# A change to a kernel

A Trainium2 kernel in Tile. Each change is traced through the code before it is run; then its result is given, and at the end why.

## The inputs

From the reference program:

~~~python
D_MODEL = 1024
BATCH = 1
SEQ = 512
DEPTH = 1
GRID_W = 64
CTX_LEN = 256
N_ADA = 6
HG_HEADS = 8
HG_DK = 128
HG_DV = 128
HG_CHUNK = 64
CONV_CH = 1024
CONV_K = 31
ATT_HEADS = 8
ATT_KV_HEADS = 4
ATT_GROUP = ATT_HEADS // ATT_KV_HEADS
HEAD_DIM = 128
ROPE_THETA = 10000.0
Q_BLOCK = 128
PEER_HEADS = 8
PEER_NKEYS = 128
PEER_EXPERTS = PEER_NKEYS * PEER_NKEYS
PEER_DQ = 256
PEER_TOPK = 16
PEER_BLOCK = 128
N_BRANCH = 3
EPS = 1e-6
ALPHA = (2 * DEPTH) ** 0.25
BETA = (8 * DEPTH) ** -0.25
IN_SPLITS = (
    ('hg_q', HG_HEADS * HG_DK),
    ('hg_f_fwd', HG_HEADS * HG_DK),
    ('hg_f_bwd', HG_HEADS * HG_DK),
    ('hg_i', HG_HEADS * HG_DV),
    ('hg_g', HG_HEADS * HG_DV),
    ('conv_glu', 2 * CONV_CH),
    ('att_q', ATT_HEADS * HEAD_DIM),
    ('att_k', ATT_KV_HEADS * HEAD_DIM),
    ('att_v', ATT_KV_HEADS * HEAD_DIM),
    ('merge_gate', N_BRANCH * D_MODEL),
)
IN_WIDTH = sum(w for _, w in IN_SPLITS)
_first_inputs = setup_inputs
~~~

The reference program's inputs, by name, type and shape:

~~~text
x: float32 [1, 512, 1024]
c: float32 [1, 1024]
ctx: float32 [1, 256, 1024]
c_ctx: float32 [1024]
w_ada: float32 [1, 1024, 6144]
b_ada: float32 [1, 6144]
w_in: float32 [1, 1024, 12288]
hg_lb_logits: float32 [1, 2, 1024]
hg_norm_g: float32 [1, 128]
w_hg_o: float32 [1, 1024, 1024]
conv_dw: float32 [1, 31, 1024]
conv_b: float32 [1, 1024]
conv_ln_g: float32 [1, 1024]
conv_ln_b: float32 [1, 1024]
w_conv_o: float32 [1, 1024, 1024]
att_qn_g: float32 [1, 128]
att_kn_g: float32 [1, 128]
w_att_o: float32 [1, 1024, 1024]
w_out: float32 [1, 1024, 1024]
ln1_g: float32 [1, 1024]
ln1_b: float32 [1, 1024]
peer_wq: float32 [1, 1024, 2048]
peer_k1: float32 [1, 128, 128]
peer_k2: float32 [1, 128, 128]
peer_u: float32 [1, 16384, 1024]
peer_v: float32 [1, 16384, 1024]
ln2_g: float32 [1, 1024]
ln2_b: float32 [1, 1024]
~~~

## The kernel

This version passes the check below.

~~~python
from contextlib import ExitStack
import numpy as np
import concourse.bass as bass
import concourse.tile as tile
from concourse import mybir
from concourse.masks import make_identity
F32 = mybir.dt.float32
F32R = mybir.dt.float32r
I32 = mybir.dt.int32
U32 = mybir.dt.uint32
U8 = mybir.dt.uint8
BF16 = mybir.dt.bfloat16
F16 = mybir.dt.float16
GS = 2.0 ** 15
AF = mybir.ActivationFunctionType
ALU = mybir.AluOpType
AX = mybir.AxisListType
PSUM = bass.MemoryType.PSUM
T, TC, D, KT = 512, 256, 1024, 8
NB, NBC = T // 128, TC // 128
H = 8
NCAND = 50
TOPK = 16
EPS = 1e-6
ALPHA = 2 ** 0.25
TINY = float(np.finfo(np.float32).tiny)
LEVELS = (1, 2, 4, 8, 16, 32, 64)
Z_Q, Z_FF, Z_FB, Z_I, Z_G, Z_CA, Z_CG, Z_AQ, Z_AK, Z_AV, Z_MG = 0, 8, 16, 24, 32, 40, 48, 56, 64, 68, 72
def host_layout(inp):
    f = np.float32
    a = {k: np.asarray(v) for k, v in inp.items()}
    def cols(w, n):
        w = w.reshape(KT, 128, w.shape[-1] // n, n)
        return np.ascontiguousarray(w.transpose(2, 1, 0, 3))
    def part(v):
        return np.ascontiguousarray(v.reshape(-1, 128).T)
    o = {}
    o['xT'] = np.ascontiguousarray(a['x'][0].T.reshape(KT, 128, T).transpose(1, 0, 2))
    o['cT'] = np.ascontiguousarray(a['ctx'][0].T.reshape(KT, 128, TC).transpose(1, 0, 2))
    o['x'] = np.ascontiguousarray(a['x'][0].reshape(NB, 128, D))
    o['cc'] = np.ascontiguousarray(np.stack([a['c'][0].reshape(KT, 128).T, a['c_ctx'].reshape(KT, 128).T], -1))
    o['w_ada'] = cols(a['w_ada'][0], 512)
    o['b_ada'] = part(a['b_ada'][0])
    o['b_row'] = np.ascontiguousarray(a['b_ada'])
    o['w_in'] = cols(a['w_in'][0], 128)
    o['lbl'] = np.ascontiguousarray(a['hg_lb_logits'][0].reshape(2, H, 128).transpose(2, 0, 1))
    o['hg_g'] = np.ascontiguousarray(a['hg_norm_g'].T)
    for n in ('w_hg_o', 'w_conv_o', 'w_att_o', 'w_out'):
        o[n] = cols(a[n][0], 128)
    o['dw'] = np.ascontiguousarray(a['conv_dw'][0].T.reshape(KT, 128, 31).transpose(1, 0, 2))
    o['cb'] = part(a['conv_b'][0])
    o['clg'] = part(a['conv_ln_g'][0])
    o['clb'] = part(a['conv_ln_b'][0])
    for n in ('att_qn_g', 'att_kn_g', 'ln1_g', 'ln1_b', 'ln2_g', 'ln2_b'):
        o[n] = np.ascontiguousarray(a[n])
    o['wq'] = cols(a['peer_wq'][0], 128)
    pu, pv = a['peer_u'][0].reshape(128, 128, KT, 128), a['peer_v'][0].reshape(128, 128, D)
    o['uT'] = np.ascontiguousarray(pu.transpose(1, 3, 2, 0)).reshape(128, 128, D)
    o['u'] = np.ascontiguousarray(a['peer_u'][0])
    o['v'] = np.ascontiguousarray(a['peer_v'][0])
    o['iota'] = np.broadcast_to(np.arange(128, dtype=f), (128, 128)).copy()
    o['k12T'] = np.ascontiguousarray(np.stack([a['peer_k1'][0].T, a['peer_k2'][0].T], 1))
    t = np.arange(T)
    row, col = (t // 64).astype(f), (t % 64).astype(f)
    inv = (10000.0 ** (-np.arange(32, dtype=f) / 32)).astype(f)
    ang = np.concatenate([row[:, None] * inv, col[:, None] * inv], -1).astype(f)
    cos = np.repeat(np.cos(ang), 2, -1).astype(f)
    sin = np.repeat(np.sin(ang), 2, -1).astype(f)
    sin[:, 0::2] *= -1
    o['cosT'] = np.ascontiguousarray(cos.T)
    o['sinT'] = np.ascontiguousarray(sin.T)
    d = np.arange(128)
    o['swap'] = (d[:, None] == (d ^ 1)[None]).astype(f)
    o['iotac'] = np.broadcast_to(np.repeat(np.arange(NCAND, dtype=f), TOPK), (128, NCAND * TOPK)).copy()
    s = np.arange(128)
    m = [((s[:, None] // (2 * h) == s[None] // (2 * h)) & (s[:, None] // h != s[None] // h)) for h in LEVELS]
    o['masks'] = np.ascontiguousarray(np.stack(m, 1).astype(f))
    return o
def body(tc, I, O):
    nc = tc.nc
    V, A, P, G = nc.vector, nc.scalar, nc.tensor, nc.gpsimd
    def dbg(name, src):
        if name in O:
            nc.sync.dma_start(O[name], src)
    def ap3(t, off, *dims):
        a = t[:]
        return bass.AP(tensor=a.tensor, offset=a.offset + off, ap=[list(a.ap[0])] + [list(d) for d in dims])
    def rowbc(src, n):
        return bass.AP(tensor=src.tensor, offset=src.offset, ap=[[0, 128], [1, n]])
    es = ExitStack()
    const = es.enter_context(tc.tile_pool(name="const", bufs=1))
    wes = ExitStack()
    wp = es.enter_context(tc.tile_pool(name="w", bufs=8))
    pmm = wes.enter_context(tc.tile_pool(name="pmm", bufs=3, space=PSUM))
    ident = const.tile([128, 128], F32, name="ident")
    make_identity(nc, ident)
    ones = const.tile([128, 1], F32, name="ones")
    V.memset(ones, 1.0)
    mhalf = const.tile([128, 8], F32, name="mhalf")
    V.memset(mhalf, -0.5)
    def wload(src, subs=(V, V)):
        raw = wp.tile([128, KT, 128], F32, name="wraw", bufs=3)
        nc.sync.dma_start(raw, src)
        his, los = [], []
        for i in range(2):
            r = raw[:, 4 * i:4 * i + 4, :]
            hi = wp.tile([128, 4, 128], F32R, name="whi")
            A.activation(hi, r, AF.Copy)
            lo = wp.tile([128, 4, 128], F32R, name="wlo")
            subs[i].tensor_sub(lo, r, hi.bitcast(F32))
            his.append(hi)
            los.append(lo)
        return his, los
    def split(hi, lo, src):
        A.activation(hi, src, AF.Copy)
        V.tensor_sub(lo, src, hi.bitcast(F32))
    def mm3(out, l, r, first, last):
        (lh, ll), (rh, rl) = l, r
        P.matmul(out, ll, rh, start=first, stop=False)
        P.matmul(out, lh, rl, start=False, stop=False)
        P.matmul(out, lh, rh, start=False, stop=last)
    def projT(out, w, x):
        for k in range(KT):
            mm3(out, [a[k // 4][:, k % 4, :] for a in w], [a[:, k, :] for a in x], k == 0, k == KT - 1)
    def pspow(out, ps, mul, tmp):
        V.tensor_scalar(tmp, ps, mul, EPS, op0=ALU.mult, op1=ALU.add)
        G.tensor_tensor(out, tmp, mhalf[:, :tmp.shape[-1]], op=ALU.pow)
    mod = const.tile([128, 48, 2], F32, name="mod")
    silc = const.tile([128, KT, 2], F32, name="silc")
    bada = const.tile([128, 48], F32, name="bada")
    cc = const.tile([128, KT, 2], F32, name="cc")
    nc.scalar.dma_start(cc, I['cc'])
    nc.scalar.dma_start(bada, I['b_ada'])
    A.activation(silc, cc, AF.Sigmoid)
    V.tensor_mul(silc, silc, cc)
    def ada(t, pool, names=("araw",), row="arow"):
        ps = pmm.tile([128, 512], F32, name="mm")
        for q_ in range(4):
            raw = pool.tile([128, 2, 512], F32, name=names[q_ % len(names)])
            nc.sync.dma_start(raw, I['w_ada'][t, :, q_ * 2:q_ * 2 + 2, :])
            for k in range(2):
                P.matmul(ps[:2, :], silc[:, q_ * 2 + k, :], raw[:, k, :], start=q_ + k == 0, stop=q_ * 2 + k == 7)
        row = pool.tile([128, 512], F32, name=row)
        V.tensor_copy(row[:2, :], ps[:2, :])
        pt = pmm.tile([128, 4, 2], F32, name="mm")
        for i in range(4):
            P.matmul(pt[:, i, :], row[:2, i * 128:(i + 1) * 128], ident[:2, :2], start=True, stop=True)
        V.tensor_tensor(mod[:, 4 * t:4 * t + 4, :], pt, bada[:, 4 * t:4 * t + 4, None].to_broadcast([128, 4, 2]), op=ALU.add)
    css = ExitStack()
    cst = css.enter_context(tc.tile_pool(name="cst", bufs=1))
    masks = cst.tile([128, 7, 128], U8, name="masks")
    hgn = cst.tile([128, 1], F32, name="hgn")
    nc.scalar.dma_start(hgn, I['hg_g'])
    dw = cst.tile([128, KT, 31], F32, name="dw")
    nc.scalar.dma_start(dw, I['dw'])
    chan = {}
    for n in ('cb', 'clg', 'clb'):
        chan[n] = cst.tile([128, KT], F32, name=n)
        nc.scalar.dma_start(chan[n], I[n])
    es1 = ExitStack()
    es2 = ExitStack()
    xp = es2.enter_context(tc.tile_pool(name="xp", bufs=1))
    xhl = [xp.tile([128, KT, T], F32R, name=n) for n in ("xh", "xl")]
    cxs = ExitStack()
    cx = cxs.enter_context(tc.tile_pool(name="cx", bufs=1))
    chl = [cx.tile([128, KT, TC], F32R, name=n) for n in ("ch", "cl")]
    hcs = ExitStack()
    hc = hcs.enter_context(tc.tile_pool(name="hc", bufs=1))
    og = hc.tile([128, H, T], F32, name="og")
    u = hc.tile([128, KT, T], F32, name="u")
    hs = ExitStack()
    hp = hs.enter_context(tc.tile_pool(name="hp", bufs=2))
    psc = hs.enter_context(tc.tile_pool(name="psc", bufs=2, space=PSUM))
    pms = hs.enter_context(tc.tile_pool(name="pms", bufs=3, space=PSUM))
    for t in range(4):
        ada(t, hp, ("F", "KS", "QP"), "sg")
    V.tensor_scalar(mod[:, 8:16, :], mod[:, 8:16, :], 1.0, None, op0=ALU.add)
    for src, hl, j, n in (('xT', xhl, 0, T), ('cT', chl, 1, TC)):
        for k in range(KT):
            raw = hp.tile([128, T], F32, name="sg")
            nc.scalar.dma_start(raw[:, :n], I[src][:, k, :])
            xm = hp.tile([128, T], F32, name="KM")
            V.tensor_scalar(xm[:, :n], raw[:, :n], mod[:, 8 + k, j:j + 1], mod[:, k, j:j + 1], op0=ALU.mult, op1=ALU.add)
            split(hl[0][:, k, :], hl[1][:, k, :], xm[:, :n])
    mf = hp.tile([128, 7, 128], F32, name="F")
    nc.scalar.dma_start(mf, I['masks'])
    V.tensor_copy(masks, mf)
    lbl = cst.tile([128, 2, H], F32, name="lbl")
    nc.scalar.dma_start(lbl, I['lbl'])
    lbe = cst.tile([128, 2, H], F32, name="lbe")
    V.tensor_sub(lbe, lbl, lbl)
    A.activation(lbe, lbe, AF.Exp)
    lbp = cst.tile([128, 2, H], F32, name="lbp")
    V.reciprocal(lbp, lbe)
    V.tensor_mul(lbp, lbp, lbe)
    lb = cst.tile([128, 2, H], F32, name="lb")
    V.tensor_sub(lb, lbp, lbp)
    omlb = cst.tile([128, 2, H], F32, name="omlb")
    V.tensor_scalar(omlb, lb, -1.0, 1.0, op0=ALU.mult, op1=ALU.add)
    def gates(ps, h, d, f, k, n):
        s = hp.tile([128, T], F32, name="sg")
        A.activation(s[:, :n], ps, AF.Sigmoid)
        V.tensor_scalar(f, s[:, :n], omlb[:, d, h:h + 1], lb[:, d, h:h + 1], op0=ALU.mult, op1=ALU.add)
        V.tensor_scalar(f, f, TINY, None, op0=ALU.max)
        s = hp.tile([128, T], F32, name="sg")
        A.activation(s[:, :n], ps, AF.Sigmoid, scale=-1.0)
        V.tensor_scalar(k, s[:, :n], omlb[:, d, h:h + 1], None, op0=ALU.mult)
    def head(h, Vx, Vc):
        wq, wf, wb, wg = [wload(I['w_in'][z + h]) for z in (Z_Q, Z_FF, Z_FB, Z_G)]
        F = hp.tile([128, 2, T], F32, name="F")
        KS = hp.tile([128, 2, T], F32, name="KS")
        QP = hp.tile([128, 2, T], F32, name="QP")
        KT_ = hp.tile([128, 6, 128], F32, name="KTt")
        S = hp.tile([128, 2, NB, 128], F32, name="S")
        for d, w in ((0, wf), (1, wb)):
            ps = pmm.tile([128, T], F32, name="mm")
            projT(ps[:, :TC], w, chl)
            fc = hp.tile([128, TC], F32, name="fc")
            kc = hp.tile([128, TC], F32, name="kc")
            gates(ps[:, :TC], h, d, fc, kc, TC)
            sc = hp.tile([128, TC + 1], F32, name="scan")
            if d == 0:
                V.memset(sc[:, TC:TC + 1], 1.0)
                V.tensor_tensor_scan(ap3(sc, TC - 1, [-1, TC]), ap3(fc, TC - 1, [-1, TC]), ap3(fc, TC - 1, [-1, TC]),
                                     initial=1.0, op0=ALU.mult, op1=ALU.bypass)
                V.tensor_mul(kc, kc, sc[:, 1:])
            else:
                V.memset(sc[:, 0:1], 1.0)
                V.tensor_tensor_scan(sc[:, 1:], fc, fc, initial=1.0, op0=ALU.mult, op1=ALU.bypass)
                V.tensor_mul(kc, kc, sc[:, :TC])
            pt = pms.tile([128, NBC, 128], F32, name="ms")
            for b in range(NBC):
                P.transpose(pt[:, b, :], kc[:, b * 128:(b + 1) * 128], ident)
            kt = hp.tile([128, NBC, 128], F32, name="kct")
            A.activation(kt, pt, AF.Copy)
            ps = pms.tile([128, 128], F32, name="ms")
            for b in range(NBC):
                P.matmul(ps, kt[:, b, :], Vc[:, b, :], start=b == 0, stop=b == NBC - 1)
            V.tensor_copy(S[:, d, 0 if d == 0 else NB - 1, :], ps)
        for d, w in ((0, wf), (1, wb)):
            ps = pmm.tile([128, T], F32, name="mm")
            projT(ps, w, xhl)
            gates(ps, h, d, F[:, d, :], KS[:, d, :], T)
        ps = pmm.tile([128, T], F32, name="mm")
        projT(ps, wq, xhl)
        s = hp.tile([128, T], F32, name="sg")
        A.activation(s, ps, AF.Sigmoid)
        q = hp.tile([128, T], F32, name="q", bufs=1)
        V.tensor_mul(q, ps, s)
        for d in range(2):
            V.tensor_mul(QP[:, d, :], q, F[:, d, :])
        scT = hp.tile([128, NB, 128], F32, name="scT")
        KM = hp.tile([128, T], F32, name="KM")
        V.tensor_add(KM, KS[:, 0, :], KS[:, 1, :])
        ps = psc.tile([128, NB, 128], F32, name="sc")
        for b in range(NB):
            P.matmul(ps[:, b, :], KM[:, b * 128:(b + 1) * 128], q[:, b * 128:(b + 1) * 128], start=True, stop=True)
        A.activation(scT, ps, AF.Copy)
        tot = F
        for li, w_ in enumerate(LEVELS):
            n = T // w_
            KM = hp.tile([128, T], F32, name="KM")
            km4 = KM[:].rearrange("p (b x i) -> p b x i", x=2, i=w_)
            A.activation(km4, ap3(KS, 0, [2 * w_, n // 2], [T + w_, 2], [1, w_]), AF.Copy)
            ps = psc.tile([128, NB, 128], F32, name="sc")
            for b in range(NB):
                P.matmul(ps[:, b, :], KM[:, b * 128:(b + 1) * 128],
                         ap3(QP, T + b * 128, [2 * w_, 64 // w_], [w_ - T, 2], [1, w_]), start=True, stop=True)
            V.copy_predicated(scT, masks[:, li:li + 1, :].to_broadcast([128, NB, 128]), ps)
            o = ap3(KS, 0, [T + w_, 2], [2 * w_, n // 2], [1, w_])
            V.tensor_tensor(o, o, ap3(tot, 1, [n - 1, 2], [2, n // 2], [0, w_]), op=ALU.mult)
            o = ap3(QP, w_, [T - w_, 2], [2 * w_, n // 2], [1, w_])
            V.tensor_tensor(o, o, ap3(tot, 0, [n + 1, 2], [2, n // 2], [0, w_]), op=ALU.mult)
            nt = hp.tile([128, 2, n // 2], F32, name=f"tot{w_}", bufs=1)
            V.tensor_tensor(nt, ap3(tot, 0, [n, 2], [2, n // 2]), ap3(tot, 1, [n, 2], [2, n // 2]), op=ALU.mult)
            tot = nt
        for d in range(2):
            pt = pms.tile([128, 3, 128], F32, name="ms")
            for j in range(3):
                b = j + d
                P.transpose(pt[:, j, :], KS[:, d, b * 128:(b + 1) * 128], ident)
            A.activation(KT_[:, 3 * d:3 * d + 3, :], pt, AF.Copy)
        for d in range(2):
            for j in range(3):
                b = j if d == 0 else 3 - j
                nb = b + 1 if d == 0 else b - 1
                ps = pms.tile([128, 128], F32, name="ms")
                P.matmul(ps, KT_[:, 3 * d + b - d, :], Vx[:, b, :], start=True, stop=True)
                V.scalar_tensor_tensor(S[:, d, nb, :], S[:, d, b, :], tot[:, d, b:b + 1], ps, op0=ALU.mult, op1=ALU.add)
        oT = pms.tile([128, NB, 128], F32, name="ms")
        for b in range(NB):
            P.matmul(oT[:, b, :], Vx[:, b, :], scT[:, b, :], start=True, stop=False)
            for d in range(2):
                P.matmul(oT[:, b, :], S[:, d, b, :], QP[:, d, b * 128:(b + 1) * 128], start=False, stop=d == 1)
        return oT, wg
    def head_out(h, oT, wg):
        sq = hp.tile([128, T], F32, name="sg")
        A.activation(sq, oT, AF.Square)
        st = pms.tile([128, NB], F32, name="ms")
        for b in range(NB):
            P.matmul(st[:, b:b + 1], sq[:, b * 128:(b + 1) * 128], ones, start=True, stop=True)
        t1 = hp.tile([128, NB], F32, name="st1")
        rs = hp.tile([128, NB], F32, name="st2")
        pspow(rs, st, 1.0 / 128, t1)
        ps = pmm.tile([128, T], F32, name="mm")
        projT(ps, wg, xhl)
        s = hp.tile([128, T], F32, name="sg")
        A.activation(s, ps, AF.Sigmoid)
        V.scalar_tensor_tensor(s, ps, hgn, s, op0=ALU.mult, op1=ALU.mult)
        V.tensor_mul(s, oT, s)
        bc = pms.tile([128, NB, 128], F32, name="ms")
        for b in range(NB):
            P.matmul(bc[:, b, :], rs[:, b:b + 1].to_broadcast([128, 128]), ident, start=True, stop=True)
        V.tensor_mul(og[:, h, :], s, bc)
    def conv(j):
        wg, wa = [wload(I['w_in'][z + j]) for z in (Z_CG, Z_CA)]
        ps = pmm.tile([128, T], F32, name="mm")
        projT(ps, wg, xhl)
        s = hp.tile([128, T], F32, name="sg")
        A.activation(s, ps, AF.Sigmoid)
        up = hp.tile([128, T + 30], F32, name="up")
        V.memset(up[:, :15], 0.0)
        V.memset(up[:, T + 15:], 0.0)
        ps = pmm.tile([128, T], F32, name="mm")
        projT(ps, wa, xhl)
        V.tensor_mul(up[:, 15:15 + T], ps, s)
        acc = u[:, j, :]
        V.tensor_scalar(acc, up[:, :T], dw[:, j, 0:1], chan['cb'][:, j:j + 1], op0=ALU.mult, op1=ALU.add)
        for i in range(1, 31):
            V.scalar_tensor_tensor(acc, up[:, i:i + T], dw[:, j, i:i + 1], acc, op0=ALU.mult, op1=ALU.add)
    for h in range(H):
        w = wload(I['w_in'][Z_I + h])
        Vt = []
        for x, n in ((xhl, NB), (chl, NBC)):
            ps = pmm.tile([128, T], F32, name="mm")
            projT(ps[:, :n * 128], w, x)
            iT = hp.tile([128, T], F32, name="sg")
            A.activation(iT[:, :n * 128], ps[:, :n * 128], AF.Copy)
            pt = pms.tile([128, n, 128], F32, name="ms")
            for b in range(n):
                P.transpose(pt[:, b, :], iT[:, b * 128:(b + 1) * 128], ident)
            v = hp.tile([128, n, 128], F32, name=f"V{n}")
            A.activation(v, pt, AF.Copy)
            Vt.append(v)
        st = head(h, *Vt)
        conv(h)
        head_out(h, *st)
    hs.close()
    dbg('og', og)
    dbg('u', u)
    mx = ExitStack()
    mixp = mx.enter_context(tc.tile_pool(name="mixp", bufs=1, side="right"))
    mix = mixp.tile([128, KT, T], F32, name="mix")
    def merge(i, ohl, wname, pool):
        for j in range(KT):
            w = wload(I['w_in'][Z_MG + 8 * i + j])
            ps = pmm.tile([128, T], F32, name="mm")
            projT(ps, w, xhl)
            s = pool.tile([128, T], F32, name="ms", bufs=2)
            A.activation(s, ps, AF.Sigmoid)
            w = wload(I[wname][j])
            ps = pmm.tile([128, T], F32, name="mm")
            projT(ps, w, ohl)
            if i == 0:
                V.tensor_mul(mix[:, j, :], ps, s)
            else:
                V.tensor_mul(s, ps, s)
                G.tensor_add(mix[:, j, :], mix[:, j, :], s)
    ms = ExitStack()
    mp = ms.enter_context(tc.tile_pool(name="mp", bufs=1))
    pst = ms.enter_context(tc.tile_pool(name="pst", bufs=2, space=PSUM))
    ohl = [mp.tile([128, KT, T], F32R, name=n) for n in ("ohi", "olo")]
    for j in range(KT):
        split(ohl[0][:, j, :], ohl[1][:, j, :], og[:, j, :])
    merge(0, ohl, 'w_hg_o', mp)
    def chan_mean(src, scale):
        st = pst.tile([128, NB], F32, name="st")
        for b in range(NB):
            for j in range(KT):
                P.matmul(st[:, b:b + 1], src[:, j, b * 128:(b + 1) * 128], ones, start=j == 0, stop=j == KT - 1)
        return st
    def bcast(cols):
        bc = pst.tile([128, NB, 128], F32, name="bc")
        for b in range(NB):
            P.matmul(bc[:, b, :], cols[:, b:b + 1].to_broadcast([128, 128]), ident, start=True, stop=True)
        return bc
    st = chan_mean(u, None)
    mu = mp.tile([128, NB], F32, name="mu")
    V.tensor_scalar(mu, st, 1.0 / D, None, op0=ALU.mult)
    bc = bcast(mu)
    sq = mp.tile([128, KT, T], F32, name="sq")
    for j in range(KT):
        V.tensor_sub(u[:, j, :], u[:, j, :], bc[:].rearrange("p b t -> p (b t)"))
        A.activation(sq[:, j, :], u[:, j, :], AF.Square)
    st = chan_mean(sq, None)
    t1 = mp.tile([128, NB], F32, name="lt")
    rs = mp.tile([128, NB], F32, name="lrs")
    pspow(rs, st, 1.0 / D, t1)
    bc = bcast(rs)
    ohl = [mp.tile([128, KT, T], F32R, name=n) for n in ("ohi", "olo")]
    for j in range(KT):
        uj = u[:, j, :]
        V.tensor_mul(uj, uj, bc[:].rearrange("p b t -> p (b t)"))
        V.tensor_scalar(uj, uj, chan['clg'][:, j:j + 1], chan['clb'][:, j:j + 1], op0=ALU.mult, op1=ALU.add)
        s = mp.tile([128, T], F32, name="ms", bufs=2)
        A.activation(s, uj, AF.Sigmoid)
        V.tensor_mul(uj, uj, s)
        split(ohl[0][:, j, :], ohl[1][:, j, :], uj)
    merge(1, ohl, 'w_conv_o', mp)
    ms.close()
    hcs.close()
    ats = ExitStack()
    ap_ = ats.enter_context(tc.tile_pool(name="ap", bufs=2))
    pss = ats.enter_context(tc.tile_pool(name="pss", bufs=1, space=PSUM))
    ppt = ats.enter_context(tc.tile_pool(name="ppt", bufs=2, space=PSUM))
    pm1 = ats.enter_context(tc.tile_pool(name="pm1", bufs=1, space=PSUM))
    cosT = ap_.tile([128, T], F32, name="cosT", bufs=1)
    sinT = ap_.tile([128, T], F32, name="sinT", bufs=1)
    swap = ap_.tile([128, 128], F32, name="swap", bufs=1)
    qng = ap_.tile([128, 2], F32, name="qng", bufs=1)
    for t_, n in ((cosT, 'cosT'), (sinT, 'sinT'), (swap, 'swap')):
        nc.scalar.dma_start(t_, I[n])
    nc.scalar.dma_start(qng[:, 0:1], I['att_qn_g'].rearrange("o d -> d o"))
    nc.scalar.dma_start(qng[:, 1:2], I['att_kn_g'].rearrange("o d -> d o"))
    ohl = [ap_.tile([128, KT, T], F32R, name=n, bufs=1) for n in ("ohi", "olo")]
    SC = 128 ** -0.5
    def stat(ps, n):
        sq = ap_.tile([128, T], F32, name="asq")
        A.activation(sq[:, :n * 128], ps[:, :n * 128], AF.Square)
        st = pm1.tile([128, NB], F32, name="m1")
        for b in range(n):
            P.matmul(st[:, b:b + 1], sq[:, b * 128:(b + 1) * 128], ones, start=True, stop=True)
        t1 = ap_.tile([128, NB], F32, name="at")
        rs = ap_.tile([128, NB], F32, name="ars")
        pspow(rs[:, :n], st[:, :n], 1.0 / 128, t1[:, :n])
        return rs
    def rope(out, zg):
        rot = pm1.tile([128, T], F32, name="m1")
        P.matmul(rot, swap, zg, start=True, stop=True)
        r = ap_.tile([128, T], F32, name="asq")
        V.tensor_mul(r, rot, sinT)
        V.tensor_mul(out, zg, cosT)
        V.tensor_add(out, out, r)
    def bcast1(cols, n):
        bc = pm1.tile([128, NB, 128], F32, name="m1")
        for b in range(n):
            P.matmul(bc[:, b, :], cols[:, b:b + 1].to_broadcast([128, 128]), ident, start=True, stop=True)
        return bc[:].rearrange("p b t -> p (b t)")
    NS = NB + NBC
    for g in range(4):
        wk, wv = wload(I['w_in'][Z_AK + g]), wload(I['w_in'][Z_AV + g])
        kT = ap_.tile([128, T + TC], F32, name="kT")
        Va = ap_.tile([128, NS, 128], F32, name="Va")
        for x, n, o_ in ((xhl, NB, 0), (chl, NBC, NB)):
            ps = pmm.tile([128, T], F32, name="mm")
            projT(ps[:, :n * 128], wk, x)
            zg = ap_.tile([128, T], F32, name="zg")
            A.activation(zg[:, :n * 128], ps[:, :n * 128], AF.Copy, scale=qng[:, 1:2])
            rs = stat(ps, n)
            k_ = kT[:, o_ * 128:(o_ + n) * 128]
            if n == NB:
                rope(k_, zg)
                V.tensor_mul(k_, k_, bcast1(rs, n))
            else:
                V.tensor_mul(k_, zg[:, :n * 128], bcast1(rs, n)[:, :n * 128])
            ps = pmm.tile([128, T], F32, name="mm")
            projT(ps[:, :n * 128], wv, x)
            vT = ap_.tile([128, T], F32, name="zg")
            A.activation(vT[:, :n * 128], ps[:, :n * 128], AF.Copy)
            pt = ppt.tile([128, NB, 128], F32, name="pt")
            for b in range(n):
                P.transpose(pt[:, b, :], vT[:, b * 128:(b + 1) * 128], ident)
            A.activation(Va[:, o_:o_ + n, :], pt[:, :n, :], AF.Copy)
        for h in (2 * g, 2 * g + 1):
            ada(4 + h, ap_)
            wq = wload(I['w_in'][Z_AQ + h])
            ps = pmm.tile([128, T], F32, name="mm")
            projT(ps, wq, xhl)
            zg = ap_.tile([128, T], F32, name="zg")
            A.activation(zg, ps, AF.Copy, scale=qng[:, 0:1])
            rs = stat(ps, NB)
            qT = ap_.tile([128, T], F32, name="qT")
            rope(qT, zg)
            V.tensor_scalar(rs, rs, SC, None, op0=ALU.mult)
            PT = ap_.tile([128, NS, T], F32, name="PT", bufs=1)
            for b in range(NB):
                S = pss.tile([128, T + TC], F32, name="S")
                P.matmul(S[:, :T], qT[:, b * 128:(b + 1) * 128], kT[:, :T], start=True, stop=True)
                P.matmul(S[:, T:], qT[:, b * 128:(b + 1) * 128], kT[:, T:], start=True, stop=True)
                m = ap_.tile([128, 1], F32, name="smax")
                V.tensor_reduce(m, S, axis=AX.X, op=ALU.max)
                V.tensor_scalar(m, m, rs[:, b:b + 1], -1.0, op0=ALU.mult, op1=ALU.mult)
                p_ = ap_.tile([128, T + TC], F32, name="P")
                sm = ap_.tile([128, 1], F32, name="ssum")
                A.activation(p_, S, AF.Exp, scale=rs[:, b:b + 1], bias=m, accum_out=sm)
                V.reciprocal(sm, sm)
                V.tensor_scalar(p_, p_, sm, None, op0=ALU.mult)
                for q_ in range(2):
                    pt = ppt.tile([128, 3, 128], F32, name="pt")
                    for j in range(3):
                        s_ = q_ * 3 + j
                        P.transpose(pt[:, j, :], p_[:, s_ * 128:(s_ + 1) * 128], ident)
                    o_ = PT[:, q_ * 3:q_ * 3 + 3, b * 128:(b + 1) * 128]
                    if q_:
                        V.tensor_copy(o_, pt)
                    else:
                        A.activation(o_, pt, AF.Copy)
            ps = pm1.tile([128, T], F32, name="m1")
            for s_ in range(NS):
                P.matmul(ps, Va[:, s_, :], PT[:, s_, :], start=s_ == 0, stop=s_ == NS - 1)
            split(ohl[0][:, h, :], ohl[1][:, h, :], ps)
    V.tensor_scalar(mod[:, 32:40, :], mod[:, 32:40, :], 1.0, None, op0=ALU.add)
    merge(2, ohl, 'w_att_o', ap_)
    ats.close()
    cxs.close()
    es2.close()
    css.close()
    dbg('mix', mix)
    ths = ExitStack()
    thp = ths.enter_context(tc.tile_pool(name="thp", bufs=1))
    thl = [thp.tile([128, KT, T], F32R, name=n) for n in ("th", "tl")]
    ops = ExitStack()
    op = ops.enter_context(tc.tile_pool(name="op", bufs=2))
    x1 = op.tile([128, NB, D], F32, name="x1", bufs=1)
    ptr = ops.enter_context(tc.tile_pool(name="ptr", bufs=3, space=PSUM))
    ohl = [op.tile([128, KT, T], F32R, name=n, bufs=1) for n in ("ohi", "olo")]
    for j in range(KT):
        split(ohl[0][:, j, :], ohl[1][:, j, :], mix[:, j, :])
    mx.close()
    x1p = es1.enter_context(tc.tile_pool(name="x1p", bufs=1, side="right"))
    thd = [x1p.tile([128, KT, T - 128], F32R, name=n) for n in ("thd", "tld")]
    ttok = x1p.tile([128, D], F32, name="ttok")
    x1d = tc.dram_tile([NB, 128, D], F32, name="x1d")
    lnr = [op.tile([128, D], F32, name=n, bufs=1) for n in ("l1g", "l1b")]
    nc.scalar.dma_start(lnr[0], rowbc(I['ln1_g'], D))
    nc.scalar.dma_start(lnr[1], rowbc(I['ln1_b'], D))
    for j in range(KT):
        w = wload(I['w_out'][j])
        ps = pmm.tile([128, T], F32, name="mm")
        projT(ps, w, ohl)
        xr = op.tile([128, T], F32, name="xr")
        nc.scalar.dma_start(xr, I['xT'][:, j, :])
        A.activation(xr, xr, AF.Copy, scale=ALPHA)
        y = op.tile([128, T], F32, name="y")
        V.scalar_tensor_tensor(y, ps, mod[:, 16 + j, 0:1], xr, op0=ALU.mult, op1=ALU.add)
        pt = ptr.tile([128, NB, 128], F32, name="pt")
        for b in range(NB):
            P.transpose(pt[:, b, :], y[:, b * 128:(b + 1) * 128], ident)
        A.activation(x1[:, :, j * 128:(j + 1) * 128], pt, AF.Copy)
    def layer_norm(xb, g_, b_, pool):
        st = pool.tile([128, 2, 6], F32, name="bst")
        for i in range(2):
            V.bn_stats(st[:, i, :], xb[:, i * 512:(i + 1) * 512])
        mv = pool.tile([128, 2], F32, name="bmv")
        V.bn_aggr(mv, st)
        rs = pool.tile([128, 1], F32, name="brs")
        pspow(rs, mv[:, 1:2], 1.0, mv[:, 1:2])
        V.tensor_scalar(xb, xb, mv[:, 0:1], rs, op0=ALU.subtract, op1=ALU.mult)
        V.tensor_mul(xb, xb, g_)
        V.tensor_add(xb, xb, b_)
    for b in range(NB):
        xb = x1[:, b, :]
        layer_norm(xb, lnr[0], lnr[1], op)
        nc.scalar.dma_start(x1d[b], xb)
        for q_ in range(2):
            pt = ptr.tile([128, NB, 128], F32, name="pt")
            for i in range(4):
                j = q_ * 4 + i
                P.transpose(pt[:, i, :], xb[:, j * 128:(j + 1) * 128], ident)
            tf = op.tile([128, 4, 128], F32, name="tf")
            for i in range(4):
                j = q_ * 4 + i
                V.tensor_scalar(tf[:, i, :], pt[:, i, :], mod[:, 32 + j, 0:1], mod[:, 24 + j, 0:1], op0=ALU.mult, op1=ALU.add)
            sl = (slice(None), slice(q_ * 4, q_ * 4 + 4), slice(b * 128, b * 128 + 128))
            split(thl[0][sl], thl[1][sl], tf)
            if b == 0:
                pt = ptr.tile([128, NB, 128], F32, name="pt")
                for i in range(4):
                    P.transpose(pt[:, i, :], tf[:, i, :], ident)
                A.activation(ttok[:, q_ * 512:(q_ + 1) * 512], pt, AF.Copy)
    dbg('x1', x1)
    dbg('ttok', ttok)
    ops.close()
    NS_ = H * TOPK
    TD = T - 128
    HI = 32
    GT = 8
    NA = 22
    NEG = -3.0e38
    ET = mybir.EngineType
    order = ExitStack()
    order.enter_context(tc.manual_schedule(engines={ET.PE, ET.DVE, ET.Activation, ET.Pool}))
    gap = es1.enter_context(tc.tile_pool(name="gap", bufs=1, side="right"))
    tks = ExitStack()
    tk = tks.enter_context(tc.tile_pool(name="tk", bufs=2))
    psk = tks.enter_context(tc.tile_pool(name="psk", bufs=4, space=PSUM))
    io8 = gap.tile([128, 128, GT], F16, name="io8")
    arun = gap.tile([128, HI, TD], F32, name="gt")
    exf = tk.tile([128, NB, H, TOPK], F32, name="exf", bufs=1)
    gat = tk.tile([128, NB, H, TOPK], F32, name="gat", bufs=1)
    keys = tk.tile([128, 2, 128], F32, name="keys", bufs=1)
    nc.sync.dma_start(keys, I['k12T'])
    iraw = tk.tile([128, 128], F32, name="iraw", bufs=1)
    nc.sync.dma_start(iraw, I['iota'])
    iotaf = tk.tile([128, NCAND, TOPK], F32, name="eq")
    nc.sync.dma_start(iotaf, I['iotac'].rearrange("p (c k) -> p c k", k=TOPK))
    iotac = tk.tile([128, NCAND, TOPK], BF16, name="iotac", bufs=1)
    vrows = I['v'].rearrange("(a b) d -> a b d", b=128)
    UV = {}
    def fetch(item):
        kind, i = item
        src = {'q': I['wq'], 'u': I['uT'], 'v': None}[kind]
        src = vrows[:, i, :] if kind == 'v' else src[i]
        if kind != 'q':
            src = src.rearrange("p (k e) -> p k e", e=128)
        UV[item] = wload(src, SUBS[kind])
    def activations(pool, name, i2, dst):
        ps = pool.tile([128, TD], F32, name=name)
        projT(ps, UV.pop(('u', i2)), thd)
        A.activation(dst, ps, AF.Gelu_apprx_tanh)
    items = []
    for h in range(H):
        items += [('q', 2 * h), ('q', 2 * h + 1)]
        items += [('u', i) for i in range(h * 1, (h + 1) * 1)]
    items += [('u', i) for i in range(H * 1, NA)]
    SUBS = {'q': (V, G), 'u': (G, G)}
    pos = [0, 0]
    def ahead(n):
        while pos[0] < min(pos[1] + n, len(items)):
            fetch(items[pos[0]])
            pos[0] += 1
    late = []
    def next_item(pool, name):
        if pos[1] == len(items):
            return
        ahead(3)
        kind, i = items[pos[1]]
        pos[1] += 1
        if kind == 'u':
            activations(pool, name, i, arun[:, i, :])
        else:
            ps = pool.tile([128, T], F32, name=name)
            projT(ps, UV.pop((kind, i)), thl)
            qT = tk.tile([128, T], F32, name="pq")
            A.activation(qT, ps, AF.Copy)
        while late:
            late.pop()()
        if kind == 'q':
            def scores():
                sc = psk.tile([128, NB, 128], F32, name="sk")
                for b in range(NB):
                    P.matmul(sc[:, b, :], qT[:, b * 128:(b + 1) * 128], keys[:, i % 2, :], start=True, stop=True)
                score[i] = sc
            late.append(scores)
    score = {}
    ahead(2)
    for k in range(KT):
        A.activation(thd[0][:, k, :], thl[0][:, k, 128:].bitcast(F32), AF.Copy)
        V.tensor_copy(thd[1][:, k, :], thl[1][:, k, 128:].bitcast(F32))
    V.tensor_copy(iotac, iotaf)
    V.tensor_copy(io8, iraw[:, :, None].to_broadcast([128, 128, GT]))
    def decode(h, b, cf, pay):
        eb = tk.tile([128, NCAND, TOPK], BF16, name="eb")
        V.tensor_tensor(eb, iotac, cf[:, b:b + 1, :].to_broadcast([128, NCAND, TOPK]), op=ALU.is_equal)
        eq = tk.tile([128, NCAND, TOPK], F32, name="eq")
        G.tensor_tensor(eq, eb, pay[:, b, :, None].to_broadcast([128, NCAND, TOPK]), op=ALU.mult)
        if b % 2:
            V.tensor_reduce(exf[:, b, h, :], eq[:].rearrange("p c k -> p k c"), axis=AX.X, op=ALU.add)
        else:
            for k in range(TOPK):
                ej = tk.tile([128, NCAND], F32, name="ej")
                A.activation(ej, eq[:, :, k], AF.Copy, accum_out=exf[:, b, h, k:k + 1])
    def best(h, s_, vv, ix):
        sc = score.pop(2 * h + s_)
        for b in range(NB):
            a_, i_ = vv[:, s_, b, :], ix[:, s_, b, :]
            V.max(a_[:, :8], sc[:, b, :])
            V.max_index(i_[:, :8], a_[:, :8], sc[:, b, :])
            wk = tk.tile([128, 128], F32, name="wk")
            V.match_replace(out=wk, in_to_replace=a_[:, :8], in_values=sc[:, b, :], imm_value=NEG)
            V.max(a_[:, 8:], wk)
            V.max_index(i_[:, 8:], a_[:, 8:], wk)
    open_ = []
    def decodes(n):
        for _ in range(min(n, len(open_))):
            decode(*open_.pop(0))
    next_item(pmm, "mm")
    for h in range(H):
        vv = tk.tile([128, 2, NB, TOPK], F32, name="vv")
        ii = tk.tile([128, 2, NB, TOPK], F32, name="ii")
        ix = tk.tile([128, 2, NB, TOPK], U32, name="ix")
        next_item(pmm, "mm")
        best(h, 0, vv, ix)
        decodes(2)
        for _ in range(1 + 1 if h + 1 < H else 1):
            next_item(pmm, "mm")
        best(h, 1, vv, ix)
        decodes(2)
        V.tensor_copy(ii, ix)
        V.tensor_scalar(ii[:, 0], ii[:, 0], 128.0, None, op0=ALU.mult)
        cand = tk.tile([128, NB, NCAND], F32, name="cand")
        pay = tk.tile([128, NB, NCAND], F32, name="pay")
        off = 0
        for i0, i1, n in ((0, 1, 16), (1, 2, 8), (2, 3, 5), (3, 4, 4), (4, 5, 3), (5, 8, 2), (8, 16, 1)):
            m = i1 - i0
            for dst, src, eng in ((cand, vv, V), (pay, ii, G)):
                eng.tensor_tensor(ap3(dst, off, [NCAND, NB], [n, m], [1, n]),
                                  ap3(src, i0, [TOPK, NB], [1, m], [0, n]),
                                  ap3(src, NB * TOPK, [TOPK, NB], [0, m], [1, n]), op=ALU.add)
            off += m * n
        top = gat[:, :, h, :]
        ci = tk.tile([128, NB, TOPK], U32, name="ci")
        for b in range(NB):
            c_ = cand[:, b, :]
            V.max(top[:, b, :8], c_)
            V.max_index(ci[:, b, :8], top[:, b, :8], c_)
            V.match_replace(out=c_, in_to_replace=top[:, b, :8], in_values=c_, imm_value=NEG)
            V.max(top[:, b, 8:], c_)
            V.max_index(ci[:, b, 8:], top[:, b, 8:], c_)
        cf = tk.tile([128, NB, TOPK], BF16, name="cf")
        V.tensor_copy(cf, ci)
        open_ += [(h, b, cf, pay) for b in range(NB)]
    next_item(pmm, "mm")
    decodes(2)
    sm = tk.tile([128, NB, H], F32, name="gsum", bufs=1)
    V.tensor_copy(sm, gat[:, :, :, 0])
    V.tensor_tensor(gat, gat, sm[:, :, :, None].to_broadcast([128, NB, H, TOPK]), op=ALU.subtract)
    A.activation(gat, gat, AF.Exp)
    V.tensor_reduce(sm, gat, axis=AX.X, op=ALU.add)
    V.reciprocal(sm, sm)
    V.tensor_tensor(gat, gat, sm[:, :, :, None].to_broadcast([128, NB, H, TOPK]), op=ALU.mult)
    next_item(pmm, "mm")
    decodes(2)
    dbg('exf', exf)
    dbg('gat', gat)
    idx0 = x1p.tile([128, NS_], I32, name="idx0")
    g0 = x1p.tile([128, NS_], F32, name="g0")
    islot = x1p.tile([128, 2, TD], F16, name="islot")
    gslot = x1p.tile([128, 2, TD], F16, name="gslot")
    V.tensor_copy(idx0, exf[:, 0].rearrange("p h k -> p (h k)"))
    for b in range(1, NB):
        ei = tk.tile([128, NS_], I32, name="ei")
        V.tensor_copy(ei, exf[:, b].rearrange("p h k -> p (h k)"))
        e2 = tk.tile([128, 2, NS_], I32, name="e2")
        V.tensor_scalar(e2[:, 0, :], ei, 7, None, op0=ALU.logical_shift_right)
        V.tensor_scalar(e2[:, 1, :], ei, 127, None, op0=ALU.bitwise_and)
        ef = tk.tile([128, 2, NS_], F32, name="ef")
        V.tensor_copy(ef, e2)
        next_item(pmm, "mm")
        pt = psk.tile([128, 3, 128], F32, name="sk")
        for i in range(2):
            P.transpose(pt[:, i, :], ef[:, i, :], ident)
        P.transpose(pt[:, 2, :], gat[:, b].rearrange("p h k -> p (h k)"), ident)
        sl = slice((b - 1) * 128, b * 128)
        V.tensor_copy(islot[:, :, sl], pt[:, :2, :])
        gr = tk.tile([128, 128], F32, name="gr")
        V.tensor_scalar(gr, pt[:, 2, :], GS, None, op0=ALU.mult)
        V.tensor_copy(gslot[:, 0, sl], gr)
        V.tensor_sub(gslot[:, 1, sl], gr, gslot[:, 0, sl])
    V.tensor_copy(g0, gat[:, 0].rearrange("p h k -> p (h k)"))
    tks.close()
    ths.close()
    wes.close()
    pes = ExitStack()
    pp = pes.enter_context(tc.tile_pool(name="pp", bufs=2))
    pacc = pes.enter_context(tc.tile_pool(name="pacc", bufs=1, space=PSUM))
    pa = pes.enter_context(tc.tile_pool(name="pa", bufs=2, space=PSUM))
    acc = [pacc.tile([128, 512], F32, name=f"acc{i}") for i in range(2 * (NB - 1))]
    ysb = pp.tile([128, D], F32, name="ysb", bufs=1)
    act = pp.tile([128, NS_], F32, name="act", bufs=1)
    def gate_chunk(c):
        gt = gap.tile([128, HI, TD], F32, name="gt") if c % 2 else pp.tile([128, HI, TD], F32, name="gt", bufs=1)
        yield gt
        for t0 in range(0, TD, 2 * GT):
            ps = pa.tile([128, 2 * GT, HI], F32, name="pa")
            mm = []
            for u_ in range(2):
                t1 = t0 + u_ * GT
                o1 = pp.tile([128, 128, GT], F16, name="o1")
                V.tensor_tensor(o1, io8, islot[:, 0:1, t1:t1 + GT].to_broadcast([128, 128, GT]), op=ALU.is_equal)
                o2 = pp.tile([128, HI, GT], F16, name="o2", bufs=1)
                V.tensor_tensor(o2, io8[:, c * HI:(c + 1) * HI, :], islot[:, 1:2, t1:t1 + GT].to_broadcast([128, HI, GT]),
                                op=ALU.is_equal)
                o3 = pp.tile([128, 2, HI, GT], F16, name="o3")
                V.tensor_tensor(o3, o2[:, None].to_broadcast([128, 2, HI, GT]),
                                gslot[:, :, None, t1:t1 + GT].to_broadcast([128, 2, HI, GT]), op=ALU.mult)
                mm.append((o1, o3))
            yield
            for u_, (o1, o3) in enumerate(mm):
                for i in range(GT):
                    for j in range(2):
                        P.matmul(ps[:, u_ * GT + i, :], o1[:, :, i], o3[:, j, :, i], start=j == 0, stop=j == 1)
            yield
            A.activation(gt[:, :, t0:t0 + 2 * GT].rearrange("p i t -> p t i"), ps, AF.Copy, scale=1.0 / GS)
            yield
    build = gate_chunk(0)
    gt = next(build)
    steps = TD // (2 * GT)
    n0 = pos[1]
    for i in range(steps):
        next(build)
        while pos[1] < len(items) and (pos[1] - n0) * steps <= i * (len(items) - n0):
            next_item(pa, "pa")
        next(build)
        next(build)
    while pos[1] < len(items):
        next_item(pa, "pa")
    SUBS.update(u=(V, V), v=(V, G))
    rows = {}
    def row(n):
        if n < 2 * NS_:
            r = pp.tile([128, D], F32, name="raw", bufs=3)
            G.indirect_dma_start(out=r, out_offset=None, in_=I['u'] if n < NS_ else I['v'],
                                 in_offset=bass.IndirectOffsetOnAxis(ap=idx0[:, n % NS_:n % NS_ + 1], axis=0))
            rows[n] = r
    for n in range(3 - 1):
        row(n)
    gathered = [0, 0.0]
    def gather_step():
        n = gathered[0]
        r = rows.pop(n)
        s_ = n % NS_
        if n < NS_:
            V.tensor_tensor_reduce(out=r, in0=r, in1=ttok, scale=1.0, scalar=0.0, op0=ALU.mult, op1=ALU.add,
                                   accum_out=act[:, s_:s_ + 1])
            if s_ == NS_ - 1:
                A.activation(act, act, AF.Gelu_apprx_tanh)
                V.tensor_mul(act, act, g0)
        elif s_ == 0:
            V.tensor_scalar(ysb, r, act[:, 0:1], None, op0=ALU.mult)
        else:
            V.scalar_tensor_tensor(ysb, r, act[:, s_:s_ + 1], ysb, op0=ALU.mult, op1=ALU.add)
        row(n + 3 - 1)
        gathered[0] += 1
        gathered[1] += 0.6 if n < NS_ else 1.2
    ph = {}
    def gated_rest(i2, gt, a_):
        V.tensor_mul(a_, a_, gt[:, i2 % HI, :])
        ph[i2] = [pp.tile([128, TD], F32R, name=n) for n in ("ph", "pl")]
        split(ph[i2][0], ph[i2][1], a_)
    NT = 128
    chunk = {0: gt}
    gates = {}
    budget = [2.7 if i < NA else 4.9 for i in range(NT)]
    rho = (3 * 55 + NS_ * 1.8) / sum(budget) * 1.03
    spent = [0.0, 0.0]
    fetch(('v', 0))
    if NA < 2:
        fetch(('u', NA))
    for i in range(0, NA, 4):
        sl = slice(i, min(i + 4, NA))
        V.tensor_mul(gt[:, sl, :], gt[:, sl, :], arun[:, sl, :])
        if i == 0:
            ph[0] = [pp.tile([128, TD], F32R, name=n) for n in ("ph", "pl")]
            split(ph[0][0], ph[0][1], gt[:, 0, :])
            fetch(('v', 1))
    tail = None
    built = 0
    for i in range(NT):
        c = i // HI
        if i % HI == 0 and c + 1 < NT // HI:
            build = gate_chunk(c + 1)
            chunk[c + 1] = next(build)
            built = 0
        if NA <= i + 2 < NT:
            fetch(('u', i + 2))
        if tail:
            next(build)
            tail = None
        n = i + 1
        if NA <= n < NT:
            a_ = pp.tile([128, TD], F32, name="a")
            ps = pa.tile([128, TD], F32, name="pa")
            projT(ps, UV.pop(('u', n)), thd)
        elif n < NA:
            ph[n] = [pp.tile([128, TD], F32R, name=m) for m in ("ph", "pl")]
            split(ph[n][0], ph[n][1], gt[:, n, :])
        if n < NT and ('v', n) not in UV:
            fetch(('v', n))
        hi_, lo_ = UV.pop(('v', i))
        p_ = ph.pop(i)
        for m in range(2):
            for b in range(NB - 1):
                mm3(acc[2 * b + m], [t_[:, b * 128:(b + 1) * 128] for t_ in p_],
                    [t_[m].rearrange("p k e -> p (k e)") for t_ in (hi_, lo_)], i == 0, i == NT - 1)
        spent[0] += budget[i]
        if c + 1 < NT // HI:
            cb = budget[c * HI:(c + 1) * HI]
            want = sum(cb[:i % HI + 1]) / sum(cb) * steps
            first = True
            while built < want - 1e-6:
                if not first:
                    next(build)
                next(build)
                next(build)
                built += 1
                spent[1] += 55 / steps
                first = False
                tail = True
            if tail and i % HI == HI - 1:
                next(build)
                tail = None
        while gathered[0] < 2 * NS_ and spent[1] + gathered[1] < rho * spent[0]:
            gather_step()
        if NA <= n < NT:
            A.activation(a_, ps, AF.Gelu_apprx_tanh)
            gated_rest(n, chunk[n // HI], a_)
    while gathered[0] < 2 * NS_:
        gather_step()
    order.close()
    fin = pp.tile([128, HI, TD], F32, name="gt", bufs=1)[:].rearrange("p i t -> p (i t)")
    fin = [fin[:, i * D:(i + 1) * D] for i in range(11)]
    g2, l2g, l2b = fin[:3]
    nc.scalar.dma_start(l2g, rowbc(I['ln2_g'], D))
    nc.scalar.dma_start(l2b, rowbc(I['ln2_b'], D))
    for q_ in range(2):
        ps = pa.tile([128, 4, 128], F32, name="pa")
        for i in range(4):
            P.matmul(ps[:, i, :], mod[:, 40 + q_ * 4 + i, 0:1].to_broadcast([128, 128]), ident, start=True, stop=True)
        A.activation(g2[:, q_ * 512:(q_ + 1) * 512], ps.rearrange("p a b -> p (a b)"), AF.Copy)
    for b in range(NB):
        xb, y = fin[3 + b], fin[7 + b]
        nc.sync.dma_start(xb, x1d[b])
        st = pp.tile([128, 2, 6], F32, name="bst")
        for n in range(2):
            sl = slice(n * 512, n * 512 + 512)
            V.tensor_mul(y[:, sl], ysb[:, sl] if b == 0 else acc[2 * (b - 1) + n], g2[:, sl])
            V.scalar_tensor_tensor(y[:, sl], xb[:, sl], ALPHA, y[:, sl], op0=ALU.mult, op1=ALU.add)
            V.bn_stats(st[:, n, :], y[:, sl])
        mv = pp.tile([128, 2], F32, name="bmv")
        V.bn_aggr(mv, st)
        rs = pp.tile([128, 1], F32, name="brs")
        pspow(rs, mv[:, 1:2], 1.0, mv[:, 1:2])
        V.tensor_scalar(mv[:, 0:1], mv[:, 0:1], rs, -1.0, op0=ALU.mult, op1=ALU.mult)
        for n in range(2):
            sl = slice(n * 512, n * 512 + 512)
            A.activation(y[:, sl], y[:, sl], AF.Identity, scale=rs, bias=mv[:, 0:1])
            V.tensor_mul(y[:, sl], y[:, sl], l2g[:, sl])
            G.tensor_add(y[:, sl], y[:, sl], l2b[:, sl])
            nc.sync.dma_start(O['out'][b][:, sl], y[:, sl])
    pes.close()
    es1.close()
    es.close()
def kernel(**inputs):
    import concourse.bacc as bacc
    from concourse.bass_utils import run_bass_kernel_spmd
    nc = bacc.Bacc("TRN2", target_bir_lowering=False, num_devices=1)
    arrays, I = {}, {}
    for name, a in host_layout(inputs).items():
        arrays[f"in_{name}_dram"] = a
        I[name] = nc.dram_tensor(f"in_{name}_dram", a.shape, mybir.dt.from_np(a.dtype), kind="ExternalInput").ap()
    out = nc.dram_tensor("out_0_dram", (NB, 128, D), F32, kind="ExternalOutput").ap()
    with tile.TileContext(nc) as tc:
        body(tc, I, {'out': out})
    r = run_bass_kernel_spmd(nc, [arrays], core_ids=[0])
    return r.results[0]["out_0_dram"].reshape(1, T, D)
~~~

## The check

Each version is built for the chip and then run in the instruction-level simulator with its race detector on. The run must end, and the outputs must be finite and agree with the reference within bounds. A version can fail by a data race, a semaphore race, a deadlock, NaN or inf, wrong values, a read of memory that it has not written, or a refusal by the build. The simulator fills memory that was never written with NaN and refuses most reads of bytes that still belong to an earlier tile. Tile gives a tile its slot at its first write; tiles of one tag take their slots in the order in which the code first writes them, while other ready work may be reordered; a deadlock over slots is found when the kernel is built.

## Change 1, to the kernel above

~~~diff
--- before.py
+++ after.py
@@ -832,7 +832,6 @@
             V.scalar_tensor_tensor(ysb, r, act[:, s_:s_ + 1], ysb, op0=ALU.mult, op1=ALU.add)
         row(n + 3 - 1)
         gathered[0] += 1
-        gathered[1] += 0.6 if n < NS_ else 1.2
     ph = {}
     def gated_rest(i2, gt, a_):
         V.tensor_mul(a_, a_, gt[:, i2 % HI, :])
@@ -854,8 +853,16 @@
             ph[0] = [pp.tile([128, TD], F32R, name=n) for n in ("ph", "pl")]
             split(ph[0][0], ph[0][1], gt[:, 0, :])
             fetch(('v', 1))
-    tail = None
     built = 0
+    copies = []
+    def flush():
+        while copies:
+            next(copies.pop())
+    def gate_step():
+        flush()
+        next(build)
+        next(build)
+        copies.append(build)
     for i in range(NT):
         c = i // HI
         if i % HI == 0 and c + 1 < NT // HI:
@@ -864,9 +871,7 @@
             built = 0
         if NA <= i + 2 < NT:
             fetch(('u', i + 2))
-        if tail:
-            next(build)
-            tail = None
+        flush()
         n = i + 1
         if NA <= n < NT:
             a_ = pp.tile([128, TD], F32, name="a")
@@ -884,27 +889,26 @@
                 mm3(acc[2 * b + m], [t_[:, b * 128:(b + 1) * 128] for t_ in p_],
                     [t_[m].rearrange("p k e -> p (k e)") for t_ in (hi_, lo_)], i == 0, i == NT - 1)
         spent[0] += budget[i]
+        todo = []
         if c + 1 < NT // HI:
             cb = budget[c * HI:(c + 1) * HI]
-            want = sum(cb[:i % HI + 1]) / sum(cb) * steps
-            first = True
+            want = min(1.0, sum(cb[:i % HI + 1]) / sum(cb[:HI - 1])) * steps
             while built < want - 1e-6:
-                if not first:
-                    next(build)
-                next(build)
-                next(build)
                 built += 1
                 spent[1] += 55 / steps
-                first = False
-                tail = True
-            if tail and i % HI == HI - 1:
-                next(build)
-                tail = None
-        while gathered[0] < 2 * NS_ and spent[1] + gathered[1] < rho * spent[0]:
-            gather_step()
+                todo.append(gate_step)
+        ng = gathered[0]
+        while ng < 2 * NS_ and spent[1] + gathered[1] < rho * spent[0]:
+            todo.append(gather_step)
+            gathered[1] += 0.6 if ng < NS_ else 1.2
+            ng += 1
+        if todo:
+            todo.pop(0)()
         if NA <= n < NT:
             A.activation(a_, ps, AF.Gelu_apprx_tanh)
             gated_rest(n, chunk[n // HI], a_)
+        for f in todo:
+            f()
     while gathered[0] < 2 * NS_:
         gather_step()
     order.close()
~~~

### Trace

1. The diff, hunk by hunk.
 - `gather_step` loses the `gathered[1] += ...` line. This is Python accounting only.
 - `tail = None` goes. `copies`, `flush()` and `gate_step()` arrive. They drive the generator `build`: tags `o1`, `o2`, `o3`, PSUM tag `pa`, and the `gt` tile.
 - The tail block at the top of the loop becomes `flush()`.
 - The pacing changes. `want` is now divided by `sum(cb[:HI - 1])` and capped at 1. Steps go into `todo`, one runs before the Gelu on `ps`, and the rest run after `gated_rest`. The forced last copy at `i % HI == HI - 1` goes.
 - No tile shape, tag or `bufs` changes, so no space sum is needed.

2. Generator phase. `gate_chunk` yields once for `gt`, then per `t0` after the VectorE masks, after the matmuls, and after `A.activation(gt[...], ps, AF.Copy, ...)`. `chunk[c + 1] = next(build)` uses the first yield. `gate_step` calls `flush()`, then two `next(build)` (masks, matmuls), then `copies.append(build)`. The next `flush()` pops that entry and one `next` emits the copy. The next `gate_step` therefore starts on the masks of the following `t0`. `steps = 384 // 16 = 24`, so 24 steps and 24 flushes make 72 calls after the first, and the last one stops at the yield after the copy. No `StopIteration` arises as long as `built` never passes 24.

3. Does `built` reach exactly 24, and when? For c = 0, `cb[:31]` holds 22 × 2.7 + 9 × 4.9 = 103.5.
 - i = 0: want = 2.7/103.5 × 24 = 0.626, so one step, built = 1.
 - i = 1: want = 1.252, built = 2. i = 2: want = 1.878, no step.
 - i = 21: want = 13.77, built = 14. i = 22: want = 14.91, built = 15. From there each trip adds 1.136, so a trip has one step or two.
 - i = 29: want = 22.86, built = 23. i = 30: numerator and denominator are sums of the same list slice, so the ratio is exactly 1.0 and built = 24.
 - i = 31: `min(1.0, ...)` holds want at 24, so there is no step.
 For c = 1 and 2, each trip adds 24/31 = 0.774: at most one step, and 24 at `i % HI == 30`.

4. Is chunk 1 complete before its first read, now that the forced copy is gone? The first read is `gated_rest(n, chunk[n // HI], a_)` at i = 31, n = 32. The last gate step runs in trip 30, and its copy comes from `flush()` at the top of trip 31, ahead of `gated_rest(32)`. All 384 columns of `gt[:, 0, :]` are written by then. The same holds at i = 63 and i = 95. The new denominator supplies what the removed block did.

5. Rebinding of `build`. At i = 32, `build = gate_chunk(c + 1)` runs before `flush()`. Could the flush advance the wrong generator? `copies` stores the generator object, not the name, and it is already empty from trip 31. `gate_step` reads `build` from the enclosing scope when called, so it uses the current one. At c = 3 no gate step is queued, and `flush()` finds an empty list.

6. PSUM tag `pa`, `bufs=2`. Each tile is one 2 KiB bank: 16 × 32 × 4 = 2048 bytes for the gate tile, 384 × 4 = 1536 for the projection. The trip with most tiles, i in 22..30 with two gate steps:
 - `flush()`: the last gate tile is copied out. The previous projection was read by its Gelu in the previous trip. Both slots are free by program order.
 - `projT(ps, ...)`: slot one.
 - `todo.pop(0)()`: the first gate step, whose own `flush()` is empty; its matmuls take slot two.
 - `A.activation(a_, ps, AF.Gelu_apprx_tanh)` releases the projection.
 - The second gate step first flushes the first gate tile's copy, then its matmuls write a free slot.
 Would a gate step before the Gelu need a third tile? Only one callable runs there, and gates precede gathers in `todo`, so the live tiles are the projection and one gate. Two slots are enough.

7. Cycle across queues under `manual_schedule`. PE's second gate matmuls wait for masks on VectorE and for an ACT release. The ACT release (Gelu, or the gate copy) waits for earlier PE matmuls. The VectorE masks stand behind `V.tensor_mul(a_, ...)` and the split's subtraction, which wait for that Gelu and for ACT's `hi`; the Gelu waits for `projT`, earlier on PE. Every wait points back in program order, so no cycle forms.

8. Tags `o1` and `o3` have two slots and a step uses two tiles. The next step's masks wait for the previous step's matmuls, issued earlier. `o2` has one slot, and its reader `o3` follows directly on VectorE. The Trainium skill's VectorE page warns that program order alone does not make a same-engine read-after-write safe; here both are pool tiles, whose dependency Tile tracks and gives a semaphore. This closes.

9. The `gt` slots. Chunk 2 shares the single `pp` slot with chunk 0. Its first write is the copy flushed no earlier than trip 32 or 33, and chunk 0's last read is n = 31 in trip 30. Chunk 3 takes the `gap` slot at trip 64 or later, after chunk 1's last read in trip 62. Chunk 1's first copy is at trip 1, after the `arun` multiplies before the loop. `fin` takes the `pp` slot after chunk 2's last read at trip 94.

10. Tags `ph` and `pl`, two slots. `gated_rest(n)` writes `ph[n]` after the matmuls of trip i have read `ph[i]`, so at most two are live. Putting it before some gathers only makes it earlier. Tag `a` is first written by the Gelu and read in `gated_rest` of the same trip.

11. Gathers. Does queueing distort the count? `ng` starts at `gathered[0]`, all earlier callables having run in their own trips, and it advances once per queued `gather_step`. `gathered[1]` takes 0.6 when `ng < NS_` and 1.2 otherwise, the same charge at the same index. No more than 256 are queued, since `ng < 2 * NS_`. Each step pops row n, reads it, then fetches row n + 2 into one of three `raw` slots; row n - 1 was read before. The closing loop takes any remainder, so `ysb` gets all 128 terms, and `act` is complete at n = 127 before n = 128 reads it.

12. Names. `gate_step`'s generator has its own `ps`, so the loop's `ps` still names the projection at the Gelu. `gather_step` has a local `n`, and `f` in `for f in todo` hides nothing used later. `tail` and `first` have no remaining reader. Accumulation into `acc` keeps `i == 0` and `i == NT - 1`; each gate pair stays adjacent in the gate tile's bank, so the zero region that the Trainium skill's PSUM page describes for a first matmul touches no other open group.

13. Weighing. No fault was found. The riskiest new access is the read of chunk c + 1 in `gated_rest` at `i % HI == 31` without the old forced copy. It is closed by `want = min(1.0, ... / sum(cb[:HI - 1])) * steps` with the `flush()` at the top of the trip. Next is the gate tile placed before the Gelu in two `pa` slots, closed by the single `todo.pop(0)()`. The forecast is that the version passes.

Verdict before the run: it passes the check (chance of passing: 95 in 100).

### Result

The version passed the check.

## Why change 1 passed

A near version read memory that it had not written, or went out of bounds:

~~~text
RuntimeError: Attempt to read data for sbuf tensor gt_13892 (id: 2284) accessed memory that's potentially conflicting with
  - gt_9783 (line 598, 
~~~

From that version to this one:

~~~diff
--- before.py
+++ after.py
@@ -893,5 +893,5 @@
         if c + 1 < NT // HI:
             cb = budget[c * HI:(c + 1) * HI]
-            want = sum(cb[:i % HI + 1]) / sum(cb) * steps
+            want = min(1.0, sum(cb[:i % HI + 1]) / sum(cb[:HI - 1])) * steps
             while built < want - 1e-6:
                 built += 1
@@ -910,6 +910,4 @@
         for f in todo:
             f()
-        if i % HI == HI - 1:
-            flush()
     while gathered[0] < 2 * NS_:
         gather_step()
~~~

Rule, from the code: every copy into `chunk[c + 1]` must be issued before `gated_rest` first reads that tile, in trip `i % HI == HI - 1`. Each copy lags its gate step by one `flush()`, so with no `flush()` between the gate step and `gated_rest` in trip `i % HI == HI - 1`, the last gate step must run a trip earlier. `want = min(1.0, sum(cb[:i % HI + 1]) / sum(cb[:HI - 1])) * steps` does that: in trip 30 the ratio is 1.0, `built` becomes 24, and the `flush()` at the top of trip 31 issues the copy for `t0 = 368`.

The near version divided by `sum(cb)`. For c = 0 that is 108.4: trip 30 gives 103.5/108.4 × 24 = 22.9, so `built` is 23, and the 24th step is queued in trip 31. `todo.pop(0)()` issues its masks and matmuls, then `V.tensor_mul(a_, a_, gt[:, i2 % HI, :])` reads all 384 columns with columns 368 to 383 uncopied. Its `flush()` under `if i % HI == HI - 1` stood after `for f in todo`, too late for this read.

The message fits: reading `gt_13892` met bytes that still belonged to `gt_9783`, an earlier tile of the same tag. It does not say which chunk these are; likely chunk 1 over `arun` in the `gap` slot. In the kernel before the change, the forced `next(build)` in `if tail and i % HI == HI - 1` came ahead of the Gelu and `gated_rest`.

On a chip. No chip run of this version is shown, and a pass in the simulator leaves that open.

The trace in hindsight. The forecast was right. Step 4 decided it, resting on step 3's count of 24 at trip 30, which recounts: 22 × 2.7 + 9 × 4.9 = 103.5, with want 22.86 at i = 29 and 24 at i = 30. One detail of step 3 is off, and step 4 repeats it: for c = 1 and 2, want at `i % HI == 29` is 30 × 24/31 = 23.23, so `built` first reaches 24 there and not at 30. The last copy then comes a trip earlier still, which leaves the conclusion of step 4 standing. The build settles the doubts over the two `pa` slots and a slot cycle in steps 6 and 7, and the simulator run settles, for the simulator only, the one over the reordered gathers in step 11. No step rested on left-out lines.

To carry over. When a generator's last copy is deferred to a later flush, count the trip in which the final step is issued and check that the flush emitting its copy precedes the first read of the finished tile, rather than merely falling in the same trip.
